# A change to a kernel

A Trainium2 kernel in raw Bass. Each change is traced through the code before it is run; then its result is given, and at the end why.

## The inputs

From the reference program:

~~~python
D_MODEL = 2048
BATCH = 1
SEQ = 512
DEPTH = 1
DEC_BATCH = 8
DEC_SEQ = 1
PAST_LEN = 2048
PAGE_SIZE = 128
MIX_WIDTH = D_MODEL
ATTN_WIDTH = MIX_WIDTH // 2
N_ATTN_HEADS = 8
DV = ATTN_WIDTH // N_ATTN_HEADS
DK = DV // 2
D_INNER = MIX_WIDTH - ATTN_WIDTH
SSM_HEADDIM = 64
N_SSM_HEADS = D_INNER // SSM_HEADDIM
N_GROUPS = 2
HEADS_PER_GROUP = N_SSM_HEADS // N_GROUPS
D_STATE = 128
CONV_W = 4
CONV_DIM = D_INNER + 2 * N_GROUPS * D_STATE
CHUNK = 128
Q_BLOCK = 128
D_FF = 4 * D_MODEL
PLE_DIM = 256
D_PROJ = 3 * ATTN_WIDTH + D_INNER + CONV_DIM + N_SSM_HEADS
NORM_EPS = 1e-6
SUBLN_EPS = 1e-5
kernel_name = "hymba_diffattn_ssd_step"
~~~

The reference program's inputs, by name, type and shape:

~~~text
x_prompt: float32 [1, 512, 2048]
x_sample: float32 [8, 1, 2048]
p_prompt: float32 [1, 1, 512, 256]
p_sample: float32 [1, 8, 1, 256]
cache_k: float32 [1, 160, 128, 8, 128]
cache_v: float32 [1, 160, 128, 8, 128]
page_table: int32 [8, 16]
state_ssm: float32 [1, 8, 16, 64, 128]
state_conv: float32 [1, 8, 3, 1536]
g_mix: float32 [1, 2048]
w_in: float32 [1, 2048, 5648]
lambda_q1: float32 [1, 64]
lambda_k1: float32 [1, 64]
lambda_q2: float32 [1, 64]
lambda_k2: float32 [1, 64]
w_subln: float32 [1, 128]
conv_w: float32 [1, 4, 1536]
conv_b: float32 [1, 1536]
dt_bias: float32 [1, 16]
a_log: float32 [1, 16]
d_skip: float32 [1, 16]
w_ssm_norm: float32 [1, 1024]
w_out: float32 [1, 2048, 2048]
g_ffn: float32 [1, 2048]
w_up: float32 [1, 2048, 8192]
w_down: float32 [1, 8192, 2048]
w_ple: float32 [1, 256, 2048]
w_ple_norm: float32 [1, 2048]
w_ple_gate: float32 [1, 2048, 2048]
g_final: float32 [2048]
~~~

## The kernel

This version passes the check below. Parts that the changes do not touch are left out, as marked.

~~~python
from contextlib import ExitStack
import concourse.bass as bass
from concourse import mybir
F32 = mybir.dt.float32
F32R = mybir.dt.float32r
I32 = mybir.dt.int32
ALU = mybir.AluOpType
ACT = mybir.ActivationFunctionType
AX = mybir.AxisListType.X
P = 128
D_MODEL = 2048
KT = D_MODEL // P
SEQ = 512
NB = 8
T = SEQ + NB
HALF = T // 2
QB = SEQ // P
PAST = 2048
PAGES = PAST // P
POOL = NB * PAGES + NB * PAGES // 4
AW = 1024
NH = 8
DK = 64
SCALE = DK ** -0.5
# ... lines 25 to 29 left out
CONV_DIM = 1536
CW = 4
CT = CONV_DIM // P
D_PROJ = 3 * AW + 1024 + CONV_DIM + NSH
D_FF = 4 * D_MODEL
CHUNKS = D_FF // 512
# ... lines 36 to 40 left out
TQ, TK, TV, TX = 0, 8, 16, 24
# ... lines 42 to 47 left out
SL_DT = 4 * 22
SL_OUT = SL_DT + 2
SL_MLP = SL_OUT + 32
SL_PLE = SL_MLP + 16 * CHUNKS
SL_GATE = SL_PLE + 8
SL_ALL = SL_GATE + 32
G_DT = 22
G_OUT = 23
G_MLP = G_OUT + 8
G_PLE = G_MLP + 10 * CHUNKS
G_GATE = G_PLE + 8
def at(c, k, i):
    return c if i is None else i * k + c
class Chain:
    def __init__(self, eng, sem):
        self.eng, self.sem, self.n = eng, sem, 0
# ... lines 64 to 67 left out
def build(nc, d, d_out):
    ctx = ExitStack()
    with ctx:
# ... lines 71 to 77 left out
        def sb(name, shape, dt, where, delta=0):
            return nc.alloc_sbuf_tensor_at(name, [P] + shape, dt, offset=off[where] + delta)[:]
        raw = sb("raw", [2, 1024], F32, "RAW")
        wh = sb("wh", [2, 1024], F32R, "WH")
        wl = sb("wl", [2, 1024], F32R, "WL")
        uh = sb("uh", [KT, T], F32R, "UH")
        ul = sb("ul", [KT, T], F32R, "UL")
        pj = sb("pj", [PT, T], F32, "PJ")
        G_MIX, G_FFN, G_PLN, G_SSM, G_SUB, G_CB = 0, 16, 32, 48, 56, 57
# ... lines 87 to 95 left out
        ident = const("ident", [P])
        ones = const("ones", [P])
        causal = const("causal", [P])
        rstd = const("rstd", [T])
        gcol = const("gcol", [G_CB + CT])
        cwcol = const("cwcol", [CW * CT])
        cst = const("cst", [CT, NB * 3])
        dtt = const("dtt", [T])
        lamc = const("lamc", [4, DK])
        lams = const("lams", [8])
        epsc = const("epsc", [2])
        ssx = const("ssx", [8])
        hcol = const("hcol", [4])
        rowm = const("rowm", [NB])
        nmx = const("nmx", [3, 2])
        sums = const("sums", [3, 2])
        ptab = const("ptab", [NB * PAGES], I32)
        rsum = const("rsum", [3, 2])
# ... lines 114 to 119 stand in the diff
        cstrow = sb("cstrow", [CONV_DIM], F32, "XX", 17408)
        kpage = sb("kpage", [4, AW], F32, "XX")
        sc = sb("sc", [NB, PAGES + 1, 16], F32, "XX", 16384)
        qbc = sb("qbc", [2, AW], F32, "XX", 25088)
        zst = sb("zst", [2, T], F32, "XX", 33280)
        qtok1 = sb("qtok1", [AW], F32, "XX", 33280)
        xsg = sb("xsg", [KT, NB], F32, "XX", 24576)
        vpage = [sb("vpage0", [4, AW], F32, "XX"), sb("vpage1", [4, AW], F32, "RAW")]
# ... lines 128 to 155 left out
            t = sb(name, shape, F32, "XX", mpos[0])
# ... lines 157 to 187 left out
        hT = pj[:, 0:KT, :]
        eT = pj[:, KT:2 * KT, :]
# ... lines 190 to 195 left out
        sq = sb("sq", [2, T], F32, "XX")
        tm = sb("tm", [2, T], F32, "XX", 4160)
# ... lines 198 to 203 left out
        ps = ctx.enter_context(nc.psum_tensor("ps", [P, 8, 512], F32))
        q_scr = nc.dram_tensor("q_scr", (NB, AW), F32, kind="Internal").ap()
        z_scr = nc.dram_tensor("z_scr", (8, P, T), F32, kind="Internal").ap()
        bc_scr = nc.dram_tensor("bc_scr", (NB, 4, NS), F32, kind="Internal").ap()
        names = {}
        def sem(name):
            names[name] = ctx.enter_context(nc.semaphore(name))
            return names[name]
        raw_landed = [sem("raw_landed0"), sem("raw_landed1")]
        hi_ready, lo_ready, w_used = sem("hi_ready"), sem("lo_ready"), sem("w_used")
# ... lines 214 to 222 stand in the diff
        s_qt, s_qtc, s_qscr, s_qbc = sem("q_turned"), sem("q_rows"), sem("q_stored"), sem("q_spread")
        s_pt = sem("page_table_landed")
        s_kp = [sem(f"k_landed{i}") for i in range(4)]
        s_km, s_kr = sem("k_multiplied"), sem("k_reduced")
        s_zst, s_zout = sem("z_staged"), sem("z_stored")
# ... lines 228 to 261 left out
        z_q, z_s, z_rt, z_o, z_h, z_l = (sem("gated_sq"), sem("gated_sum"), sem("gated_rms"),
                                        sem("gated_norm"), sem("mix_hi"), sem("mix_lo"))
        h_x, h_p, h_pt, h_pc = sem("x3_landed"), sem("p_landed"), sem("p_turned"), sem("p_hi")
        h_pl = sem("p_lo")
        h_e, h_q, h_a = sem("h_ready"), sem("sq_ready"), sem("sq_added")
# ... lines 267 to 273 stand in the diff
        def y_quarter(u):
            q, r_ = u // 4, u % 4
            n = P if q < QB else NB
            dst = yt[:, q] if q < QB else ys[0:NB]
            c0, c1 = r_ * 512, (r_ + 1) * 512
            return ps[0:n, Y_BANKS[u % 7], :], dst[:, c0:c1], ssx[0:n, q:q + 1], gfin[0:n, c0:c1]
# ... lines 280 to 285 left out
        halves = lambda ap: ap.rearrange("p (h n) -> p h n", h=2)
        GB = [0, 4]
        def bank_view(g, m):
            b = GB[g % 2] + 2 * m
            return ps[:, b:b + 2, 0:HALF]
        def group_view(g):
            b = GB[g % 2]
            return ps[:, b:b + 4, 0:HALF].rearrange("p (m h) n -> p m h n", h=2)
        @block.sync
        def _(sp):
            for q in range(QB):
                sp.dma_start(xt[:, q, :], d["x_prompt"][0, q * P:(q + 1) * P, :]).then_inc(s_x, 16)
            sp.dma_start(xs[0:NB, :], d["x_sample"][:, 0, :]).then_inc(s_xs, 16)
            def load(src, c, per=0, i=None, elems=1024, k=4):
                sp.wait_ge(lo_ready, at(c + 1, per, i))
                dst = raw[:, c % 2, 0:elems].rearrange("p (k n) -> p k n", k=k)
# ... lines 302 to 383 left out
            src = d["state_ssm"][0].rearrange("b h p n -> (h p) b n")
            dst = d_out["ssm_sample"][0].rearrange("b h p n -> (h p) b n")
# ... lines 386 to 450 left out
        def _(act):
            A = act.activation
            chain = Chain(act, act_step)
            act.sem_inc(s_zout, 16)
            vec = lambda name: d[name][0].rearrange("(t p) -> t p", p=P)
            act.dma_start(grow[G_MIX:G_MIX + 16], vec("g_mix")).then_inc(s_small, 16)
            act.dma_start(grow[G_FFN:G_FFN + 16], vec("g_ffn")).then_inc(s_small, 16)
            act.dma_start(grow[G_PLN:G_PLN + 16], vec("w_ple_norm")).then_inc(s_small, 16)
            act.dma_start(grow[G_SSM:G_SSM + 8], vec("w_ssm_norm")).then_inc(s_small, 16)
            act.dma_start(grow[G_SUB:G_SUB + 1], vec("w_subln")).then_inc(s_small, 16)
            act.dma_start(grow[G_CB:G_CB + CT], vec("conv_b")).then_inc(s_small, 16)
            act.dma_start(cwrow[0:CW * CT], d["conv_w"][0].rearrange("j (t p) -> (j t) p", p=P))\
                .then_inc(s_small, 16)
            act.dma_start(cstrow[0:NB * 3], d["state_conv"][0].rearrange("b j n -> (b j) n"))\
# ... lines 465 to 518 stand in the diff
            A(vstok[0:NB, :].rearrange("p (b n) -> p b n", b=2), ps[0:NB, 6:8, :], ACT.Copy).then_inc(s_vso, 1)
            for t in range(NH):
                for tok, b, turned, done in ((ktok, 2 * t % 4, s_kt, s_kto), (vtok, (2 * t + 1) % 4, s_vt, s_vto)):
                    act.wait_ge(turned, t + 1)
                    A(tok[:, :, t * P:(t + 1) * P], ps[:, b, :].rearrange("p (q n) -> p q n", q=QB),
                      ACT.Copy).then_inc(done, 1)
# ... lines 525 to 529 left out
            A(sc, sc, ACT.Exp, scale=SCALE).then_inc(s_dex, 1)
            UN = NH * QB
            def a_exp(u):
                n = (u % QB + 1) * P
                act.wait_ge(a_nm, u + 1)
                for c in range(2):
                    A(se[:, u % 3, c, 0:n], se[:, u % 3, c, 0:n], ACT.Exp, bias=nmx[:, u % 3, c:c + 1],
                      scale=SCALE, accum_out=sums[:, u % 3, c:c + 1]).then_inc(a_e, 1)
# ... lines 538 to 555 left out
            def a_tap(j):
# ... lines 557 to 560 left out
                A(yb[:, j % 3, 0:SEQ], pj[:, TX + j, 0:SEQ], ACT.Identity,
                  bias=gcol[:, G_CB + j:G_CB + j + 1],
                  scale=cwcol[:, 3 * CT + j:3 * CT + j + 1]).then_inc(c_i, 1)
# ... lines 564 to 641 left out
            def gated_root(g):
                act.wait_ge(z_s, g + 1)
                A(halves(tmp[:, g]), ps[:, 2 * g:2 * g + 2, 0:HALF], ACT.Sqrt, bias=epsc[:, 0:1],
                  scale=1.0 / 512).then_inc(z_rt, 1)
# ... lines 646 to 655 left out
            act.wait_ge(n_o, NH + 1)
            for t in range(NH):
                A(uh[:, t], pj[:, TQ + t, :], ACT.Copy).then_inc(z_h, 1)
# ... lines 659 to 664 left out
            for t in range(8):
                act.wait_ge(z_o, t + 1)
                A(uh[:, 8 + t], pj[:, TY + t, :], ACT.Copy).then_inc(z_h, 1)
            for k in range(2):
                act.wait_ge(h_pt, k + 1)
                A(ph[:, k, 0:SEQ], ps[:, 2 * k, :], ACT.Copy).then_inc(h_pc, 1)
                A(ph[:, k, SEQ:T], ps[:, 2 * k + 1, 0:NB], ACT.Copy).then_inc(h_pc, 1)
            def square(c, per, i):
                act.wait_ge(h_e, at(c + 1, per, i))
# ... lines 674 to 687 stand in the diff
                    .then_inc(h_rt, 1)
            def hidden(c, per, i, slot, m):
                act.wait_ge(m_t, at(2 * (c + 1), 2 * per, i))
                act.wait_ge(m_l, at(c + 1, per, i))
                chain(A(sq, tm, ACT.Square))
                A(hh[:, slot, 2 * m:2 * m + 2], sq, ACT.Copy).then_inc(m_q, 1)
# ... lines 694 to 714 left out
            up(SL_PLE - 22, 2 * CHUNKS - 2, 0, 0, None, 1)
            down(SL_PLE - 14, 0, None)
            def h_split(j):
                act.wait_ge(group_free, G_PLE - 8 + j + 3)
                A(uh[:, 2 * j:2 * j + 2], hT[:, 2 * j:2 * j + 2], ACT.Copy).then_inc(s_uh, 1)
            act.wait_ge(w_used, SL_PLE - 16 + 2)
            for j in range(1, 8):
                hi(SL_PLE - 6 + j)
# ... lines 723 to 763 stand in the diff
              scale=1.0 / D_MODEL).then_inc(h_rt, 1)
            act.wait_ge(y_s, 2)
            for q in range(QB + 1):
                act.wait_ge(y_t, 4 * q + 1)
                src, dst, rms, _ = y_quarter(4 * q)
                A(dst, src, ACT.Copy, scale=rms).then_inc(y_c, 1)
        @block.gpsimd
        def _(pool):
            step = Chain(pool, pool_step)
            pool.sem_inc(s_km, 1)
# ... lines 774 to 780 left out
            pool.affine_select(out=rowm[0:NB], in_=rowm[0:NB], compare_op=ALU.not_equal, fill=0.0, base=0,
                               pattern=[[-1, NB]], channel_multiplier=1).then_inc(s_const, 1)
            pool.memset(ones, 1.0).then_inc(s_const, 1)
            pool.memset(epsc[:, 0:1], EPS).then_inc(s_const, 1)
            pool.memset(epsc[:, 1:2], EPS_SUB).then_inc(s_const, 1)
# ... lines 786 to 845 left out
            pool.wait_ge(z_l, KT)
            step(pool.memset(acc, 0.0))
            pool.sem_inc(h_a, 1)
            def add_squares(c, per, i):
                pool.wait_ge(h_q, at(c + 1, per, i))
                step(pool.tensor_tensor(acc, acc, sq[:, 0], ALU.add))
                ins = pool.tensor_tensor(acc, acc, sq[:, 1], ALU.add)
                ins.then_inc(h_a, 1)
                pool.wait_ge(h_a, at(c + 2, per, i))
            n0 = step.n
# ... lines 856 to 858 left out
            step.n = n0 + 8
            pool.wait_ge(h_rt, 1)
            step(pool.memset(acc, 0.0))
            n0 = step.n
            with pool.Fori(0, 8) as i:
                step.n = i * 1 + n0
                add_squares(8, 1, i)
            step.n = n0 + 8
# ... lines 867 to 877 stand in the diff
                _, dst, _, gain = y_quarter(4 * q)
                pool.tensor_tensor(dst, dst, gain, ALU.mult).then_inc(y_p, 1)
        @block.tensor
        def _(pe):
            pe.sem_inc(w_used, 2)
            pe.sem_inc(s_vu, 2)
# ... lines 884 to 915 stand in the diff
                s = c % 2
                n = len(kts)
                for x, (k, xh, xl) in enumerate(kts):
                    for m in range(ms):
                        a = k * kstep + m * mstep
                        h_, l_ = wh[:, s, a:a + P], wl[:, s, a:a + P]
                        st, en = first and x == 0, last and x == n - 1
                        for f in range(2):
                            mm(ps[:, bank + 2 * m + f, 0:HALF], h_, xh[:, f * HALF:(f + 1) * HALF],
                               start=st, stop=False)
                            mm(ps[:, bank + 2 * m + f, 0:HALF], h_, xl[:, f * HALF:(f + 1) * HALF],
                               start=False, stop=False)
                        for f in range(2):
                            z = mm(ps[:, bank + 2 * m + f, 0:HALF], l_, xh[:, f * HALF:(f + 1) * HALF],
                                   start=False, stop=en)
                z.then_inc(w_used, 1)
            def group(n, g, per_n, per_g, i):
                pe.wait_ge(group_free, at(g + 1, per_g, i))
# ... lines 934 to 950 stand in the diff
                     j == 0, j == 1, GB[G_DT % 2], P)
            pe.wait_ge(group_free, G_OUT + 2)
            for base_t, b, out in ((TK, 4, s_rt3), (TV, 6, s_rt3)):
                for t in range(NH):
                    last = pe.transpose(ps[0:NB, b + t // 4, t % 4 * P:(t % 4 + 1) * P],
                                        pj[:, base_t + t, SEQ:T], ident)
# ... lines 957 to 1168 left out
            def residual(g, m0):
                for m in range(2):
                    col = (2 * m0 + m) * P
                    b = GB[g % 2] + 2 * m
                    for q in range(QB):
                        x_ = xt3[:, q, col:col + P]
                        lo_c, hi_c = q * P, (q + 1) * P
# ... lines 1176 to 1213 left out
            for j in range(4):
                pe.wait_ge(s_ul, KT + 4 * (j + 1))
                slab(SL_MLP + j, 0, None, [(k, uh[:, 4 * j + k], ul[:, 4 * j + k]) for k in range(4)], 2,
                     j == 0, j == 3, GB[G_MLP % 2], 256)
            pe.wait_ge(h_a, 9)
# ... lines 1219 to 1231 left out
            for g in range(8):
                pe.wait_ge(group_free, G_PLE + g + 1)
                slab(SL_PLE + g, 0, None, [(k, ph[:, k], pl[:, k]) for k in range(2)], 2, True, True,
                     GB[(G_PLE + g) % 2], 256)
            pe.wait_ge(s_ul, 2 * KT + 8)
            group(SL_GATE, G_GATE, 0, 0, None)
            pe.wait_ge(h_a, 17)
# ... lines 1239 to 1247 stand in the diff
                    pe.wait_ge(x_h, 8)
                if u == 3:
                    pe.wait_ge(x_h, 9)
                if u == 4:
                    pe.wait_ge(group_free, G_GATE + 10)
                    pe.wait_ge(h_a, 25)
                    for q in range(QB):
                        mm(ps[:, 0, q:q + 1], acc[:, q * P:(q + 1) * P], ones[:, 0:1], start=True, stop=True)
                    mm(ps[0:NB, 0, QB:QB + 1], acc[:, SEQ:T], ones[:, 0:1], start=True, stop=True).then_inc(h_s, 1)
# ... lines 1257 to 1264 left out
                for k in range(4):
                    kt = 4 * r_ + k
                    rows = hT[:, kt, q * P:(q + 1) * P] if q < QB else hT[:, kt, SEQ:T]
                    last = pe.transpose(out[:, k * P:(k + 1) * P], rows, ident)
                last.then_inc(y_t, 1)
        @block.vector
        def _(dve):
            tt, stt_, ts = dve.tensor_tensor, dve.scalar_tensor_tensor, dve.tensor_scalar
# ... lines 1273 to 1313 stand in the diff
            dve.wait_ge(s_lame, 1)
# ... lines 1315 to 1368 stand in the diff
            dve.wait_ge(s_kso, 1)
            link(tt(qtok[0:NB, :], qtok[0:NB, :], kstok[0:NB, :], ALU.mult))
            link(dve.tensor_reduce(sn[0:NB, :], qtok[0:NB, :].rearrange("p (c n) -> p c n", n=DK), AX, ALU.add))
            dve.wait_ge(s_dc, 12)
            dve.wait_ge(s_kr, 4 + NB * PAGES)
            scf = sc.rearrange("p b g c -> p b (g c)")
            link(tt(scf[:, :, 0:256], scf[:, :, 0:256],
# ... lines 1376 to 1380 left out
            dve.tensor_reduce(dm(dmx), by_head, AX, ALU.max).then_inc(s_dv, 1)
            dve.wait_ge(s_dp, 1)
            link(dve.tensor_reduce(dm1, ps[:, 7, 0:P], AX, ALU.max))
            ts(ddiag, ident, dm1[:, 0:1], -1.0, ALU.mult, ALU.mult).then_inc(s_dv, 1)
            dve.wait_ge(s_dp, 2)
            nb = dm(ps[:, 4, 0:P]).unsqueeze(2).to_broadcast([P, NB, PAGES + 1, 16])
            tt(sc, sc, nb, ALU.add).then_inc(s_dv, 1)
            dve.wait_ge(s_dex, 1)
            dve.tensor_reduce(dm(dmx), by_head, AX, ALU.add).then_inc(s_dv, 1)
# ... lines 1390 to 1458 left out
            X, E, U, L, M = [v[0:NSH] for v in sp5]
# ... lines 1460 to 1552 left out
            for c in range(QB):
                src = ps[:, 2 * (c % 2):2 * (c % 2) + 2, :]
                dst = sall[:, c].rearrange("p (b n) -> p b n", b=2)
# ... lines 1556 to 1594 left out
            def mix_low(src, dst, k):
                dve.wait_ge(z_h, k + 1)
                tt(ul[:, dst], pj[:, src, :], uh[:, dst].bitcast(F32), ALU.subtract).then_inc(z_l, 1)
            def gated_norm(g):
                for t in range(4 * g, 4 * g + 4):
                    y_ = pj[:, TY + t, :]
                    stt_(y_, y_, gcol[:, G_SSM + t:G_SSM + t + 1], tmp[:, g], ALU.mult, ALU.mult).then_inc(z_o, 1)
# ... lines 1602 to 1611 left out
            link(dve.reciprocal(tmp[:, 1], tmp[:, 1]))
            gated_norm(1)
            for t in range(8):
                mix_low(TY + t, 8 + t, 8 + t)
            for k in range(2):
                dve.wait_ge(h_pc, 2 * k + 2)
# ... lines 1618 to 1635 stand in the diff
                for m in range(2):
                    stt_(halves(tm[:, m]), bank_view(g, m), 0.0, halves(rstd), ALU.max, ALU.mult)\
                        .then_inc(m_t, 1)
                dve.wait_ge(m_t, at(2 * c + 2, 2 * per_c, i))
                dve.sem_inc(group_free, 1)
# ... lines 1641 to 1654 left out
            def down_add(n, g, j, per_n, i):
                dve.wait_ge(w_used, at(n + j + 1, per_n, i))
                x_ = hT[:, 2 * j:2 * j + 2].rearrange("p m (h n) -> p m h n", h=2)
                tt(x_, x_, group_view(g + j), ALU.add).then_inc(group_free, 1)
# ... lines 1659 to 1674 left out
            def h_split(j):
                dve.wait_ge(s_uh, 2 * KT + j + 1)
                tt(ul[:, 2 * j:2 * j + 2], hT[:, 2 * j:2 * j + 2], uh[:, 2 * j:2 * j + 2].bitcast(F32),
                   ALU.subtract).then_inc(s_ul, 1)
            for j in range(8):
                down_add(SL_PLE - 6, g + 10, j, 0, None)
                if j < 7:
                    lo(SL_PLE - 6 + j + 1)
                if j:
# ... lines 1684 to 1726 stand in the diff
            dve.wait_ge(y_s, 2)
            dve.wait_ge(y_g, 16)
            for u in range(4 * (QB + 1)):
                if u % 4:
                    dve.wait_ge(y_t, u + 1)
                    src, dst, rms, gain = y_quarter(u)
                    stt_(dst, src, rms, gain, ALU.mult, ALU.mult).then_inc(y_d, 1)
# ... lines 1734 to 1757 left out
~~~

## The check

Each version is built for the chip and then run in the instruction-level simulator with its race detector on. The run must end, and the outputs must be finite and agree with the reference within bounds. A version can fail by a data race, a semaphore race, a deadlock, NaN or inf, wrong values, a read of memory that it has not written, or a refusal by the build. The simulator fills memory that was never written with NaN and refuses most reads of bytes that still belong to an earlier tile.

## Change 1, to the kernel above

~~~diff
--- before.py
+++ after.py
@@ -114,6 +114,7 @@
         xt = sb("xt", [QB, D_MODEL], F32, "PJ")
         xs = sb("xs", [D_MODEL], F32, "PJ", 32768)
         junk = sb("junk", [D_MODEL], F32, "XX")
+        junk2 = sb("junk2", [D_MODEL], F32, "XX", 25088)
         rdiag = sb("rdiag", [QB, P], F32, "XX", 8192)
         grow = sb("grow", [P], F32, "XX", 16384)
         cwrow = sb("cwrow", [P], F32, "XX", 16896)
@@ -214,9 +215,9 @@
         group_free = sem("group_free")
         dve_step, act_step, pool_step = sem("dve_step"), sem("act_step"), sem("pool_step")
         s_x = sem("x_landed")
-        s_xs, s_small = sem("xs_landed"), sem("small_landed")
+        s_xs, s_small, s_rest = sem("xs_landed"), sem("gains_landed"), sem("small_rest_landed")
         s_const, s_gt, s_gc = sem("consts_ready"), sem("gain_turned"), sem("gain_copied")
-        s_ss, s_rt = sem("squares_summed"), sem("rstd_by_token")
+        s_sq, s_ss, s_rt = sem("squares_of_vector"), sem("squares_summed"), sem("rstd_by_token")
         s_rb, s_rd = sem("rstd_spread"), sem("rstd_copied")
         s_xT, s_uh, s_ul = sem("x_turned"), sem("u_hi"), sem("u_lo")
         s_xsT, s_us = sem("xs_turned"), sem("us_done")
@@ -267,7 +268,8 @@
         h_s, h_rt = sem("norm_sum"), sem("norm_root")
         m_t, m_q, m_l = sem("relu_scaled"), sem("hidden_hi"), sem("hidden_lo")
         p_e = sem("e_ready")
-        x_e, x_r, x_m, x_h = sem("gate_sigmoid"), sem("gate_scaled"), sem("gate_times_e"), sem("h_final")
+        x_i, x_m = sem("e_rstd_ready"), sem("e_scaled")
+        x_e, x_r, x_h = sem("gate_sigmoid"), sem("gate_times_e"), sem("h_final")
         y_g, y_s, y_t, y_c = sem("gfin_landed"), sem("y_rstd"), sem("y_turned"), sem("y_copied_act")
         y_p, y_d = sem("y_gained_pool"), sem("y_copied_dve")
         Y_BANKS = (4, 5, 6, 7, 1, 2, 3)
@@ -465,54 +467,50 @@
                 .then_inc(s_small, 16)
             for n, name in enumerate(("dt_bias", "a_log", "d_skip")):
                 act.dma_start(hcol[0:NSH, (0, 1, 3)[n]:(0, 1, 3)[n] + 1],
-                              d[name][0].rearrange("(h o) -> h o", o=1)).then_inc(s_small, 16)
+                              d[name][0].rearrange("(h o) -> h o", o=1)).then_inc(s_rest, 16)
             for n, name in enumerate(("lambda_q1", "lambda_k1", "lambda_q2", "lambda_k2")):
-                act.dma_start(lamc[:, n, :], d[name][0:1, :].to_broadcast([P, DK])).then_inc(s_small, 16)
-            def hi(c, per=0, i=None):
+                act.dma_start(lamc[:, n, :], d[name][0:1, :].to_broadcast([P, DK])).then_inc(s_rest, 16)
+            def hi(c, per=0, i=None, elems=1024):
                 act.wait_ge(raw_landed[c % 2], at(16 * (c // 2 + 1), 8 * per, i))
                 act.wait_ge(w_used, at(c + 1, per, i))
-                A(wh[:, c % 2], raw[:, c % 2], ACT.Copy).then_inc(hi_ready, 1)
+                A(wh[:, c % 2, 0:elems], raw[:, c % 2, 0:elems], ACT.Copy).then_inc(hi_ready, 1)
             act.wait_ge(s_x, 16 * QB)
-            for q in range(QB):
+            for q in range(2):
                 chain(A(junk, xt[:, q, :], ACT.Square, accum_out=ssx[:, q:q + 1]))
-            act.wait_ge(s_xs, 16)
-            chain(A(junk[0:NB], xs[0:NB, :], ACT.Square, accum_out=ssx[0:NB, 4:5]))
-            act.wait_ge(s_const, 4)
-            A(ssx[:, 0:4], ssx[:, 0:4], ACT.Sqrt, bias=epsc[:, 0:1], scale=1.0 / D_MODEL).then_inc(s_ss, 1)
-            A(ssx[0:NB, 4:5], ssx[0:NB, 4:5], ACT.Sqrt, bias=epsc[0:NB, 0:1], scale=1.0 / D_MODEL)\
-                .then_inc(s_ss, 1)
             act.wait_ge(s_gc, 2)
             for k in range(KT):
+                if k == 8:
+                    act.wait_ge(s_xs, 16)
+                    chain(A(junk[0:NB], xs[0:NB, :], ACT.Square, accum_out=ssx[0:NB, 4:5]))
+                    act.wait_ge(s_const, 4)
+                    act.wait_ge(s_sq, 2)
+                    A(ssx[:, 0:4], ssx[:, 0:4], ACT.Sqrt, bias=epsc[:, 0:1], scale=1.0 / D_MODEL).then_inc(s_ss, 1)
+                    A(ssx[0:NB, 4:5], ssx[0:NB, 4:5], ACT.Sqrt, bias=epsc[0:NB, 0:1], scale=1.0 / D_MODEL)\
+                        .then_inc(s_ss, 1)
                 act.wait_ge(s_xT, k + 1)
-                A(uh[:, k, 0:SEQ], ps[:, k % 4, :], ACT.Copy, scale=gcol[:, G_MIX + k:G_MIX + k + 1])\
+                A(uh[:, k, 0:SEQ], ps[:, 4 + k % 4, :], ACT.Copy, scale=gcol[:, G_MIX + k:G_MIX + k + 1])\
                     .then_inc(s_uh, 1)
                 if k == 1:
                     hi(0)
                 if k == 3:
                     hi(1)
+                if k == 11:
+                    hi(2)
+            hi(3)
             act.wait_ge(s_lam, 2)
             A(lams[:, 0:2], lams[:, 0:2], ACT.Exp).then_inc(s_lame, 1)
-            def hi8(c, i):
-                for j in range(8):
-                    hi(c + j, 8, i)
-            with act.Fori(0, 2) as i:
-                hi8(2, i)
-            act.wait_ge(s_qt, 1)
-            A(qtok1[0:NB, :].rearrange("p (b n) -> p b n", b=2), ps[0:NB, 0:2, :], ACT.Copy)\
-                .then_inc(s_qtc, 1)
-            act.wait_ge(s_qtc, 1)
-            act.dma_start(q_scr, qtok1[0:NB, :]).then_inc(s_qscr, 16)
-            with act.Fori(0, 4) as i:
-                hi8(18, i)
-            with act.Fori(0, 2) as i:
-                for m in range(2):
-                    for j in range(4):
-                        hi(50 + 4 * m + j, 8, i)
-                    act.wait_ge(s_zst, at(m + 1, 2, i))
-                    act.dma_start(z_scr[bass.ds(at(2 * m, 4, i), 2)].rearrange("t p n -> p t n"), zst)\
-                        .then_inc(s_zout, 16)
-            with act.Fori(0, 3) as i:
-                hi8(66, i)
+            for c in range(4, 90):
+                hi(c)
+                if c == 18:
+                    act.wait_ge(s_qt, 1)
+                    A(qtok1[0:NB, :].rearrange("p (b n) -> p b n", b=2), ps[0:NB, 4:6, :], ACT.Copy)\
+                        .then_inc(s_qtc, 1)
+                    act.wait_ge(s_qtc, 1)
+                    act.dma_start(q_scr, qtok1[0:NB, :]).then_inc(s_qscr, 16)
+                if c in (53, 57, 61, 65):
+                    m = (c - 53) // 4
+                    act.wait_ge(s_zst, m + 1)
+                    act.dma_start(z_scr[2 * m:2 * m + 2].rearrange("t p n -> p t n"), zst).then_inc(s_zout, 16)
             act.wait_ge(s_rt3, 1)
             A(kstok[0:NB, :].rearrange("p (b n) -> p b n", b=2), ps[0:NB, 4:6, :], ACT.Copy).then_inc(s_kso, 1)
             act.wait_ge(s_rt3, 2)
@@ -674,14 +672,23 @@
                 act.wait_ge(h_a, at(c + 1, per, i))
                 src = hT[:, bass.ds(at(2 * c, 2 * per, i), 2), :] if i is not None else hT[:, 2 * c:2 * c + 2, :]
                 A(sq, src, ACT.Square).then_inc(h_q, 1)
-            with act.Fori(0, 8) as i:
+            def u_hi(k):
+                A(uh[:, k], hT[:, k], ACT.Copy, scale=gcol[:, G_FFN + k:G_FFN + k + 1]).then_inc(s_uh, 1)
+            for g in range(7):
                 for j in range(4):
-                    hi(SL_OUT + 2 + j, 4, i)
-                square(0, 1, i)
-            for k in range(KT):
-                if k == 0:
-                    act.wait_ge(w_used, SL_MLP + 2)
-                A(uh[:, k], hT[:, k], ACT.Copy, scale=gcol[:, G_FFN + k:G_FFN + k + 1]).then_inc(s_uh, 1)
+                    hi(SL_OUT + 2 + 4 * g + j)
+                square(g, 0, None)
+            for j in range(4):
+                hi(SL_OUT + 30 + j)
+                if j < 3:
+                    for k in range(4 * j, 4 * j + 4):
+                        u_hi(k)
+            u_hi(12)
+            u_hi(13)
+            act.wait_ge(h_e, 8)
+            u_hi(14)
+            u_hi(15)
+            square(7, 0, None)
             def root(n):
                 act.wait_ge(h_s, n)
                 A(halves(rstd), ps[:, 0:2, 0:HALF], ACT.Sqrt, bias=epsc[:, 0:1], scale=1.0 / D_MODEL)\
@@ -723,41 +730,36 @@
                 h_split(j - 1)
             h_split(7)
             for g in range(8):
-                hi(SL_PLE + 2 + g)
+                if g < 6:
+                    hi(SL_PLE + 2 + g, elems=512)
+                else:
+                    hi(SL_PLE + 2 + g)
                 act.wait_ge(w_used, SL_PLE + g + 3)
                 act.wait_ge(h_a, 8 + g + 1)
                 if g == 0:
                     act.wait_ge(m_l, 2 * CHUNKS + 1)
                 A(sq.rearrange("p m (h n) -> p m h n", h=2), group_view(G_PLE + g), ACT.Square).then_inc(h_q, 1)
-            def gate(c, per, i):
-                act.wait_ge(w_used, at(SL_GATE + 4 * (c + 1) + 2, 4 * per, i))
-                act.wait_ge(x_h, at(c + 1, per, i))
+            def gate(c):
+                act.wait_ge(w_used, SL_GATE + 4 * (c + 1) + 2)
+                act.wait_ge(x_h, c + 1)
                 A(tm.rearrange("p m (h n) -> p m h n", h=2), group_view(G_GATE + c), ACT.Sigmoid).then_inc(x_e, 1)
-                act.wait_ge(x_e, at(c + 1, per, i))
+                act.wait_ge(x_e, c + 1)
                 act.sem_inc(group_free, 1)
-            def gate_sq(c, per, i):
-                act.wait_ge(x_h, at(c + 2, per, i))
-                act.wait_ge(h_a, at(16 + c + 1, per, i))
-                src = hT[:, bass.ds(at(2 * c, 2 * per, i), 2), :] if i is not None else hT[:, 2 * c:2 * c + 2, :]
-                A(sq, src, ACT.Square).then_inc(h_q, 1)
+            def gate_sq(c):
+                act.wait_ge(x_h, c + 2)
+                act.wait_ge(h_a, 16 + c + 1)
+                A(sq, hT[:, 2 * c:2 * c + 2, :], ACT.Square).then_inc(h_q, 1)
             for j in range(4):
                 hi(SL_GATE + 2 + j)
             root(2)
             act.wait_ge(p_e, 16)
-            with act.Fori(0, 3) as i:
-                for m in range(2):
-                    gate(m, 2, i)
-                    for j in range(2):
-                        hi(SL_GATE + 6 + 4 * m + j, 8, i)
-                    gate_sq(m, 2, i)
-                    for j in range(2, 4):
-                        hi(SL_GATE + 6 + 4 * m + j, 8, i)
-            for m in range(2):
-                gate(6 + m, 0, None)
-                if m == 0:
-                    hi(SL_ALL - 2)
-                    hi(SL_ALL - 1)
-                gate_sq(6 + m, 0, None)
+            for c in range(8):
+                gate(c)
+                for j in range(4):
+                    if SL_GATE + 6 + 4 * c + j < SL_ALL:
+                        hi(SL_GATE + 6 + 4 * c + j)
+                    if j == 1:
+                        gate_sq(c)
             act.wait_ge(h_s, 3)
             A(ssx[:, 0:QB], ps[:, 0, 0:QB], ACT.Sqrt, bias=epsc[:, 0:1], scale=1.0 / D_MODEL).then_inc(h_rt, 1)
             A(ssx[0:NB, QB:QB + 1], ps[0:NB, 0, QB:QB + 1], ACT.Sqrt, bias=epsc[0:NB, 0:1],
@@ -867,11 +869,19 @@
             pool.wait_ge(h_rt, 2)
             step(pool.memset(acc, 0.0))
             n0 = step.n
-            with pool.Fori(0, 8) as i:
-                pool.wait_ge(x_r, at(1, 1, i))
-                pool.tensor_tensor(tm, tm, eT[:, bass.ds(i * 2, 2), :], ALU.mult).then_inc(x_m, 1)
-                step.n = i * 1 + n0
-                add_squares(16, 1, i)
+            pool.wait_ge(x_i, 1)
+            for c in range(8):
+                if c == 0:
+                    for e in range(2):
+                        pool.tensor_tensor(eT[:, 2 * e:2 * e + 2, :], eT[:, 2 * e:2 * e + 2, :],
+                                           rstd.unsqueeze(1).to_broadcast([P, 2, T]), ALU.mult).then_inc(x_m, 1)
+                elif c < 7:
+                    e = c + 1
+                    pool.tensor_tensor(eT[:, 2 * e:2 * e + 2, :], eT[:, 2 * e:2 * e + 2, :],
+                                       rstd.unsqueeze(1).to_broadcast([P, 2, T]), ALU.mult).then_inc(x_m, 1)
+                step.n = n0 + c
+                add_squares(16 + c, 0, None)
+            step.n = n0 + 8
             pool.wait_ge(y_g, 16)
             for q in range(QB + 1):
                 pool.wait_ge(y_c, q + 1)
@@ -884,32 +894,28 @@
             pe.sem_inc(group_free, 2)
             mm = pe.matmul
             pe.wait_ge(s_const, 4)
-            pe.wait_ge(s_small, 16 * 15)
-            pe.transpose(ps[:, 4, 0:G_CB + CT], grow[0:G_CB + CT, :], ident[0:G_CB + CT, 0:G_CB + CT]).then_inc(s_gt, 1)
-            pe.transpose(ps[:, 5, 0:48], cwrow[0:48, :], ident[0:48, 0:48]).then_inc(s_gt, 1)
+            pe.wait_ge(s_small, 16 * 8)
+            pe.transpose(ps[:, 0, 0:G_CB + CT], grow[0:G_CB + CT, :], ident[0:G_CB + CT, 0:G_CB + CT]).then_inc(s_gt, 1)
+            pe.transpose(ps[:, 1, 0:48], cwrow[0:48, :], ident[0:48, 0:48]).then_inc(s_gt, 1)
             for t in range(CT):
-                last = pe.transpose(ps[:, 6, 24 * t:24 * t + 24], cstrow[0:24, t * P:(t + 1) * P],
+                last = pe.transpose(ps[:, 2, 24 * t:24 * t + 24], cstrow[0:24, t * P:(t + 1) * P],
                                     ident[0:24, 0:24])
             last.then_inc(s_gt, 1)
             pe.wait_ge(s_xs, 16)
             for k in range(KT):
-                last = pe.transpose(ps[:, 7, 8 * k:8 * k + 8], xs[0:NB, k * P:(k + 1) * P],
+                last = pe.transpose(ps[:, 3, 8 * k:8 * k + 8], xs[0:NB, k * P:(k + 1) * P],
                                     ident[0:NB, 0:NB])
             last.then_inc(s_xsT, 1)
             pe.wait_ge(s_x, 16 * QB)
-            for k in range(KT):
+            def turn_x(k):
                 if k >= 4:
                     pe.wait_ge(s_ul, k - 3)
                 for q in range(QB):
-                    last = pe.transpose(ps[:, k % 4, q * P:(q + 1) * P], xt[:, q, k * P:(k + 1) * P], ident)
+                    last = pe.transpose(ps[:, 4 + k % 4, q * P:(q + 1) * P], xt[:, q, k * P:(k + 1) * P], ident)
                 last.then_inc(s_xT, 1)
+            for k in range(8):
+                turn_x(k)
             pe.wait_ge(s_gc, 4)
-            pe.wait_ge(s_rt, 5)
-            for q in range(QB):
-                mm(ps[:, 4, q * P:(q + 1) * P], ones, rdiag[:, q, :], start=True, stop=True)
-            mm(ps[:, 5, 0:NB], ones[0:NB, :], junk[0:NB, 0:NB], start=True, stop=True).then_inc(s_rb, 1)
-            pe.wait_ge(s_rd, 2)
-            pe.wait_ge(s_ul, KT)
             pe.wait_ge(s_us, 1)
             def slab(c, per, i, kts, ms, first, last, bank, kstep, mstep=P):
                 pe.wait_ge(lo_ready, at(c + 3, per, i))
@@ -934,17 +940,36 @@
                 for j in range(4):
                     slab(n + j, per_n, i, [(k, uh[:, 4 * j + k], ul[:, 4 * j + k]) for k in range(4)], 2,
                          j == 0, j == 3, GB[g % 2], 256)
-            with pe.Fori(0, 2) as i:
-                group(0, 0, 8, 2, i)
-                group(4, 1, 8, 2, i)
-            pe.wait_ge(group_free, 6)
-            for t in range(NH):
-                last = pe.transpose(ps[0:NB, t // 4, t % 4 * P:(t % 4 + 1) * P], pj[:, TQ + t, SEQ:T], ident)
-            last.then_inc(s_qt, 1)
+            pe.wait_ge(group_free, 1)
+            for j in range(4):
+                pe.wait_ge(s_ul, 4 * (j + 1))
+                slab(j, 0, None, [(k, uh[:, 4 * j + k], ul[:, 4 * j + k]) for k in range(4)], 2,
+                     j == 0, j == 3, GB[0], 256)
+                if j < 2:
+                    for k in range(8 + 4 * j, 12 + 4 * j):
+                        turn_x(k)
+                if j == 2:
+                    pe.wait_ge(s_rt, 5)
+                    pe.wait_ge(s_ul, KT)
+                    for q in range(QB):
+                        mm(ps[:, 4, q * P:(q + 1) * P], ones, rdiag[:, q, :], start=True, stop=True)
+                    mm(ps[:, 5, 0:NB], ones[0:NB, :], junk[0:NB, 0:NB], start=True, stop=True).then_inc(s_rb, 1)
+            pe.wait_ge(s_rd, 2)
+            for g in range(1, 4):
+                group(4 * g, g, 0, 0, None)
+            pe.wait_ge(group_free, 5)
+            for j in range(4):
+                slab(16 + j, 0, None, [(k, uh[:, 4 * j + k], ul[:, 4 * j + k]) for k in range(4)], 2,
+                     j == 0, j == 3, GB[0], 256)
+                if j == 0:
+                    pe.wait_ge(group_free, 6)
+                    for t in range(NH):
+                        last = pe.transpose(ps[0:NB, 4 + t // 4, t % 4 * P:(t % 4 + 1) * P],
+                                            pj[:, TQ + t, SEQ:T], ident)
+                    last.then_inc(s_qt, 1)
             pe.wait_ge(s_qtc, 1)
-            with pe.Fori(0, 9) as i:
-                group(16, 4, 8, 2, i)
-                group(20, 5, 8, 2, i)
+            for g in range(5, 22):
+                group(4 * g, g, 0, 0, None)
             pe.wait_ge(group_free, G_DT + 1)
             for j in range(2):
                 slab(SL_DT + j, 0, None, [(k, uh[:, 8 * j + k], ul[:, 8 * j + k]) for k in range(8)], 1,
@@ -1239,9 +1264,8 @@
             norm_sum(G_GATE + 2, 2)
             pe.wait_ge(h_rt, 2)
             group(SL_GATE + 4, G_GATE + 1, 0, 0, None)
-            with pe.Fori(0, 3) as i:
-                group(SL_GATE + 8, G_GATE + 2, 8, 2, i)
-                group(SL_GATE + 12, G_GATE + 3, 8, 2, i)
+            for g in range(2, 8):
+                group(SL_GATE + 4 * g, G_GATE + g, 0, 0, None)
             for u in range(4 * (QB + 1)):
                 if u == 0:
                     pe.wait_ge(group_free, G_GATE + 9)
@@ -1273,41 +1297,52 @@
             link = Chain(dve, dve_step)
             dve.sem_inc(lo_ready, 2)
             dve.sem_inc(s_kr, 4)
-            def lo(c, per=0, i=None):
+            def lo(c, per=0, i=None, elems=1024):
                 dve.wait_ge(hi_ready, at(c + 1, per, i))
-                tt(wl[:, c % 2], raw[:, c % 2], wh[:, c % 2].bitcast(F32), ALU.subtract).then_inc(lo_ready, 1)
+                tt(wl[:, c % 2, 0:elems], raw[:, c % 2, 0:elems], wh[:, c % 2, 0:elems].bitcast(F32),
+                   ALU.subtract).then_inc(lo_ready, 1)
             dve.wait_ge(s_gt, 3)
-            dve.tensor_copy(gcol, ps[:, 4, 0:G_CB + CT]).then_inc(s_gc, 1)
-            dve.tensor_copy(cwcol, ps[:, 5, 0:48]).then_inc(s_gc, 1)
-            dve.tensor_copy(cst, ps[:, 6, 0:288].rearrange("p (t n) -> p t n", t=CT)).then_inc(s_gc, 1)
+            dve.tensor_copy(gcol, ps[:, 0, 0:G_CB + CT]).then_inc(s_gc, 1)
+            dve.tensor_copy(cwcol, ps[:, 1, 0:48]).then_inc(s_gc, 1)
+            dve.tensor_copy(cst, ps[:, 2, 0:288].rearrange("p (t n) -> p t n", t=CT)).then_inc(s_gc, 1)
             dve.wait_ge(s_xsT, 1)
             dve.wait_ge(s_gc, 3)
-            xs_T = ps[:, 7, 0:P].rearrange("p (k n) -> p k n", k=KT)
+            xs_T = ps[:, 3, 0:P].rearrange("p (k n) -> p k n", k=KT)
             g_bcast = gcol[:, G_MIX:G_MIX + KT].unsqueeze(2).to_broadcast([P, KT, NB])
             link(tt(xsg, xs_T, g_bcast, ALU.mult))
             link(dve.tensor_copy(uh[:, :, SEQ:T], xsg))
             tt(ul[:, :, SEQ:T], xsg, uh[:, :, SEQ:T].bitcast(F32), ALU.subtract).then_inc(s_us, 1)
             ts(gcol[:, G_SUB:G_SUB + 1], gcol[:, G_SUB:G_SUB + 1], 1.0 - LAM_INIT, None, ALU.mult)\
                 .then_inc(s_gc, 1)
-            dve.wait_ge(s_ss, 2)
-            link(dve.reciprocal(ssx[:, 0:4], ssx[:, 0:4]))
-            link(dve.reciprocal(ssx[0:NB, 4:5], ssx[0:NB, 4:5]))
-            for q in range(QB):
-                ts(rdiag[:, q, :], ident, ssx[:, q:q + 1], None, ALU.mult).then_inc(s_rt, 1)
-            ts(junk[0:NB, 0:NB], ident[0:NB, 0:NB], ssx[0:NB, 4:5], None, ALU.mult).then_inc(s_rt, 1)
+            dve.wait_ge(s_x, 16 * QB)
+            for q in range(2, QB):
+                if q > 2:
+                    dve.wait_ge(s_sq, 1)
+                dve.tensor_tensor_reduce(junk2, xt[:, q, :], xt[:, q, :], 1.0, 0.0, ALU.mult, ALU.add,
+                                         ssx[:, q:q + 1]).then_inc(s_sq, 1)
             for k in range(KT):
                 dve.wait_ge(s_uh, k + 1)
-                stt_(ul[:, k, 0:SEQ], ps[:, k % 4, :], gcol[:, G_MIX + k:G_MIX + k + 1],
+                stt_(ul[:, k, 0:SEQ], ps[:, 4 + k % 4, :], gcol[:, G_MIX + k:G_MIX + k + 1],
                      uh[:, k, 0:SEQ].bitcast(F32), ALU.mult, ALU.subtract).then_inc(s_ul, 1)
                 if k == 2:
                     lo(0)
-                if k == 4:
+                if k == 3:
                     lo(1)
+                if k == 8:
+                    dve.wait_ge(s_ss, 2)
+                    link(dve.reciprocal(ssx[:, 0:4], ssx[:, 0:4]))
+                    link(dve.reciprocal(ssx[0:NB, 4:5], ssx[0:NB, 4:5]))
+                    for q in range(QB):
+                        ts(rdiag[:, q, :], ident, ssx[:, q:q + 1], None, ALU.mult).then_inc(s_rt, 1)
+                    ts(junk[0:NB, 0:NB], ident[0:NB, 0:NB], ssx[0:NB, 4:5], None, ALU.mult).then_inc(s_rt, 1)
+                if k == 11:
+                    lo(2)
+            lo(3)
             dve.wait_ge(s_rb, 1)
             dve.tensor_copy(rstd[:, 0:SEQ], ps[:, 4, :]).then_inc(s_rd, 1)
             dve.tensor_copy(rstd[:, SEQ:T], ps[:, 5, 0:NB]).then_inc(s_rd, 1)
             dve.wait_ge(s_rd, 2)
-            dve.wait_ge(s_small, 16 * 15)
+            dve.wait_ge(s_rest, 16 * 7)
             for n in range(2):
                 dve.tensor_tensor_reduce(lamc[:, 2 * n, :], lamc[:, 2 * n, :], lamc[:, 2 * n + 1, :], 1.0, 0.0,
                                          ALU.mult, ALU.add, lams[:, n:n + 1]).then_inc(s_lam, 1)
@@ -1315,54 +1350,36 @@
             link(tt(lams[:, 2:3], lams[:, 1:2], lams[:, 0:1], ALU.subtract))
             link(ts(lams[:, 3:4], lams[:, 2:3], -LAM_INIT, None, ALU.add))
             r_b = halves(rstd).unsqueeze(1).to_broadcast([P, 2, 2, HALF])
-            def evac(g, per, i, dst):
-                dve.wait_ge(w_used, at(4 * (g + 1) + 2, 4 * per, i))
+            def evac(g, dst):
+                dve.wait_ge(w_used, 4 * (g + 1) + 2)
                 tt(dst.rearrange("p m (h n) -> p m h n", h=2), group_view(g), r_b, ALU.mult)\
                     .then_inc(group_free, 1)
-            def keys(b0, i, j):
-                for pg in range(2 * j, 2 * j + 2):
-                    dve.wait_ge(s_km, at(16 * b0 + pg + 2, 16, i))
-                    dve.tensor_reduce(sc[:, bass.ds(at(b0, 1, i), 1), pg, :],
-                                      kpage[:, pg % 4].rearrange("p (c n) -> p c n", n=DK).unsqueeze(1),
-                                      AX, ALU.add).then_inc(s_kr, 1)
-            def tiles(c, k, i):
-                return pj[:, bass.ds(at(c, k, i), 2), :]
-            with dve.Fori(0, 2) as i:
-                for j in range(8):
-                    lo(2 + j, 8, i)
-                    if j % 4 == 3:
-                        evac(j // 4, 2, i, tiles(2 * (j // 4), 4, i))
-            with dve.Fori(0, 4) as i:
-                for j in range(8):
-                    lo(18 + j, 8, i)
-                    keys(0, i, j)
-                    if j % 4 == 3:
-                        evac(4 + j // 4, 2, i, tiles(8 + 2 * (j // 4), 4, i))
-            with dve.Fori(0, 2) as i:
-                for j in range(8):
-                    lo(50 + j, 8, i)
-                    keys(4, i, j)
-                    if j % 4 == 3:
-                        m = j // 4
-                        if m == 0:
-                            dve.wait_ge(s_zout, at(16, 32, i))
-                        else:
-                            dve.wait_ge(s_zout, at(32, 32, i))
-                        dve.wait_ge(w_used, at(4 * (12 + m + 1) + 2, 8, i))
-                        tt(zst.rearrange("p m (h n) -> p m h n", h=2), group_view(m), r_b, ALU.mult)\
+            def keys(pg):
+                dve.wait_ge(s_km, pg + 2)
+                dve.tensor_reduce(sc[:, pg // PAGES, pg % PAGES, :],
+                                  kpage[:, pg % 4].rearrange("p (c n) -> p c n", n=DK), AX, ALU.add)\
+                    .then_inc(s_kr, 1)
+            for c in range(88):
+                if c >= 2:
+                    lo(2 + c)
+                if 16 <= c < 80:
+                    keys(2 * (c - 16))
+                    keys(2 * (c - 16) + 1)
+                if c % 4 == 3:
+                    g = c // 4
+                    if g < 4:
+                        evac(g, pj[:, TQ + 2 * g:TQ + 2 * g + 2])
+                    elif g < 12:
+                        evac(g, pj[:, TK + 2 * (g - 4):TK + 2 * (g - 4) + 2])
+                    elif g < 16:
+                        dve.wait_ge(s_zout, 16 * (g - 11))
+                        dve.wait_ge(w_used, 4 * (g + 1) + 2)
+                        tt(zst.rearrange("p m (h n) -> p m h n", h=2), group_view(g), r_b, ALU.mult)\
                             .then_inc(s_zst, 1)
-                        dve.wait_ge(s_zst, at(m + 1, 2, i))
+                        dve.wait_ge(s_zst, g - 11)
                         dve.sem_inc(group_free, 1)
-            with dve.Fori(0, 2) as i:
-                for j in range(8):
-                    lo(66 + j, 8, i)
-                    keys(6, i, j)
-                    if j % 4 == 3:
-                        evac(16 + j // 4, 2, i, tiles(24 + 2 * (j // 4), 4, i))
-            for j in range(8):
-                lo(82 + j)
-                if j % 4 == 3:
-                    evac(20 + j // 4, 0, None, pj[:, 32 + 2 * (j // 4):34 + 2 * (j // 4), :])
+                    else:
+                        evac(g, pj[:, TX + 2 * (g - 16):TX + 2 * (g - 16) + 2])
             dve.wait_ge(w_used, SL_OUT + 2)
             tt(halves(dtt[0:NSH]), ps[0:NSH, 0:2, 0:HALF], halves(rstd[0:NSH]), ALU.mult).then_inc(group_free, 1)
             dve.wait_ge(s_qre, 16)
@@ -1618,18 +1635,23 @@
                 tt(pl[:, k, 0:SEQ], ps[:, 2 * k, :], ph[:, k, 0:SEQ].bitcast(F32), ALU.subtract).then_inc(h_pl, 1)
                 tt(pl[:, k, SEQ:T], ps[:, 2 * k + 1, 0:NB], ph[:, k, SEQ:T].bitcast(F32), ALU.subtract)\
                     .then_inc(h_pl, 1)
+            def u_lo(k):
+                dve.wait_ge(s_uh, KT + k + 1)
+                stt_(ul[:, k], hT[:, k], gcol[:, G_FFN + k:G_FFN + k + 1], uh[:, k].bitcast(F32),
+                     ALU.mult, ALU.subtract).then_inc(s_ul, 1)
             for g in range(8):
                 for j in range(4):
                     lo(SL_OUT + 2 + 4 * g + j)
+                    if g == 7 and j < 3:
+                        for k in range(4 * j, 4 * j + 4):
+                            u_lo(k)
                 dve.wait_ge(w_used, SL_OUT + 4 * (g + 1) + 2)
                 dve.tensor_copy(hT[:, 2 * g:2 * g + 2].rearrange("p m (h n) -> p m h n", h=2),
                                 group_view(G_OUT + g)).then_inc(h_e, 1)
                 dve.wait_ge(h_e, g + 1)
                 dve.sem_inc(group_free, 1)
-            for k in range(KT):
-                dve.wait_ge(s_uh, KT + k + 1)
-                stt_(ul[:, k], hT[:, k], gcol[:, G_FFN + k:G_FFN + k + 1], uh[:, k].bitcast(F32),
-                     ALU.mult, ALU.subtract).then_inc(s_ul, 1)
+            for k in range(12, KT):
+                u_lo(k)
             dve.sem_inc(m_l, 1)
             def relu(n, g, c, per_n, per_c, i):
                 dve.wait_ge(w_used, at(n, per_n, i))
@@ -1684,43 +1706,41 @@
                     h_split(j - 1)
             h_split(7)
             for g in range(8):
-                lo(SL_PLE + 2 + g)
-                dve.wait_ge(h_q, 8 + g + 1)
+                if g < 6:
+                    lo(SL_PLE + 2 + g, elems=512)
+                else:
+                    lo(SL_PLE + 2 + g)
+                dve.wait_ge(w_used, SL_PLE + g + 3)
                 for m in range(2):
                     k = 2 * g + m
                     ts(halves(eT[:, k]), bank_view(G_PLE + g, m), gcol[:, G_PLN + k:G_PLN + k + 1], None,
                        ALU.mult).then_inc(p_e, 1)
                 dve.wait_ge(p_e, 2 * (g + 1))
+                dve.wait_ge(h_q, 8 + g + 1)
                 dve.sem_inc(group_free, 1)
             lo(SL_GATE + 2)
             lo(SL_GATE + 3)
             dve.sem_inc(x_h, 1)
-            def gate_scale(c, per, i):
-                dve.wait_ge(x_e, at(c + 1, per, i))
-                tt(tm, tm, rstd.unsqueeze(1).to_broadcast([P, 2, T]), ALU.mult).then_inc(x_r, 1)
-            def gate_add(c, per, i):
-                dve.wait_ge(x_m, at(c + 1, per, i))
-                x_ = hT[:, bass.ds(at(2 * c, 2 * per, i), 2), :] if i is not None else hT[:, 2 * c:2 * c + 2, :]
-                tt(x_, x_, tm, ALU.add).then_inc(x_h, 1)
+            def gate_e(c):
+                dve.wait_ge(x_e, c + 1)
+                dve.wait_ge(x_m, c + 1)
+                tt(tm, tm, eT[:, 2 * c:2 * c + 2, :], ALU.mult).then_inc(x_r, 1)
+            def gate_add(c):
+                dve.wait_ge(x_r, c + 1)
+                tt(hT[:, 2 * c:2 * c + 2, :], hT[:, 2 * c:2 * c + 2, :], tm, ALU.add).then_inc(x_h, 1)
             lo(SL_GATE + 4)
             lo(SL_GATE + 5)
             dve.wait_ge(h_rt, 2)
-            link(dve.reciprocal(rstd, rstd))
-            with dve.Fori(0, 3) as i:
-                for m in range(2):
-                    lo(SL_GATE + 6 + 4 * m, 8, i)
-                    gate_scale(m, 2, i)
-                    lo(SL_GATE + 7 + 4 * m, 8, i)
-                    gate_add(m, 2, i)
-                    for j in range(2, 4):
-                        lo(SL_GATE + 6 + 4 * m + j, 8, i)
-            for m in range(2):
-                if m == 0:
-                    lo(SL_ALL - 2)
-                gate_scale(6 + m, 0, None)
-                if m == 0:
-                    lo(SL_ALL - 1)
-                gate_add(6 + m, 0, None)
+            dve.reciprocal(rstd, rstd).then_inc(x_i, 1)
+            for c in range(8):
+                lo_c = SL_GATE + 6 + 4 * c
+                if lo_c < SL_ALL:
+                    lo(lo_c)
+                gate_e(c)
+                gate_add(c)
+                for j in range(1, 4):
+                    if lo_c + j < SL_ALL:
+                        lo(lo_c + j)
             dve.wait_ge(h_rt, 4)
             dve.reciprocal(ssx[:, 0:QB], ssx[:, 0:QB]).then_inc(y_s, 1)
             dve.reciprocal(ssx[0:NB, QB:QB + 1], ssx[0:NB, QB:QB + 1]).then_inc(y_s, 1)
~~~

### Trace

1. The hunks in order.
 - `junk2` is added at XX 25088.
 - `s_small` is split into 8 + 7 loads (`s_rest`). `s_sq`, `x_i` and a new role for `x_m` are added.
 - ACT: `hi` takes `elems`. Two of the four squares move to DVE. x is turned through banks 4-7. `hi` is unrolled over 4..89, with the q copy at c=18 and z stores at 53, 57, 61, 65.
 - ACT: `u_hi` is interleaved with the last OUT slabs. PLE `hi` uses 512 elements. The gate loop is unrolled.
 - Pool: multiplies `eT` by `rstd` in place.
 - PE: small transposes go to banks 0-3. `turn_x` is mixed with slabs 0-3. q is turned after slab 16.
 - DVE: two sums, moved reciprocals, unrolled `evac`/`keys`, early `u_lo`, PLE scaling without the leading `h_q` wait, and `gate_e`.

2. Space at `junk2`. It covers 25088..33280. `xsg` is 24576..25088, `zst`/`qtok1` start at 33280, and `cstrow` ends at 23552. Among the printed allocations only `qbc` shares the bytes, and it is filled from q, long after DVE's sums. Nothing printed overlaps it in time.

3. Small loads. `s_small` counts five vectors after G_MIX's group (MIX, FFN, PLN, SSM, SUB, CB make six), plus `cwrow` and `cstrow`: 8, matching `16 * 8`. `s_rest` counts 3 + 4 = 7, matching `16 * 7`. Any other waiter on `s_small` would stand in left-out lines.

4. Sums of squares. ACT writes `ssx` columns 0 and 1 through `chain`. DVE writes 2 and 3, with `s_sq` 1 then 2 and a wait between them for `junk2`. ACT's Sqrt stands behind `act.wait_ge(s_sq, 2)`. All four columns are written before the read.

5. Does the start deadlock? PE turns k=0..7; k=4 needs `s_ul` 1, k=7 needs 4. ACT runs `hi(0)` after k=1 and `hi(1)` after k=3; these need `w_used` 1 and 2, and the initial value is 2. Slab 0 needs `lo_ready` 3, which is 2 plus `lo(0)`. PE then turns 8..11 (`s_ul` 5..8). Slab 1 needs `lo_ready` 4. PE turns 12..15 (`s_ul` 9..12).
 DVE at k=8 waits `s_ss` 2, which ACT raises before its own `uh[8]`. ACT `hi(2)` after k=11 needs `w_used` 3, slab 0. Slab 2 needs `lo(2)`, which DVE runs after k=11. Then `s_rt` 5 and `s_ul` 16 are reachable, because all of x is already turned. `lo(3)` follows the loop and gives slab 3 its 6. No cycle.

6. Banks at the start. Banks 0-3 are read by DVE before `s_us`/`s_gc` 4, and PE waits for both before slab 0. Bank 4 is reused for k=8 behind `s_ul` 5, so k=4 is done. The `rstd` matmuls into 4 and 5 follow `s_ul` 16, and group 1 follows `s_rd` 2. `evac(0)` overwrites `xt` after `w_used` 6, slab 3; every turn precedes that slab, and ACT's and DVE's sums precede `s_ss`.

7. q at slab 16. PE waits `group_free` 5 (three evacuations + 2), runs slab 16, waits 6 and turns q into banks 4, 5. DVE at c=15 runs `lo(17)`, whose `hi(17)` needs `w_used` 18, slab 15, and then `evac(3)`. ACT's `hi(18)` needs `w_used` 19, slab 16, before the `s_qt` wait. Does SP issue load 18 only after `s_qscr`? Those lines are left out; the printed ones show no cycle. Group 5 is behind `s_qtc`.

8. Middle and end. `keys` at c=16 takes pages 0, 1; at c=48 pages 64, 65; at c=79 pages 126, 127, each with `s_km` pg+2. g=12 waits `s_zout` 16 (the initial value), g=15 waits 64. ACT sends m=0..3. `evac(21)` writes tiles 34, 35. `lo` ends at 89, as does `hi`.

9. Does early `u_hi` overwrite operands of OUT? `hi(SL_OUT+30)` waits `w_used` SL_OUT+31, so slab SL_OUT+28 is done. By `group`'s mapping that slab reads `uh[0:4]`, exactly what is written next. The next pairs are slab 29 with 4..7 and slab 30 with 8..11; `hi(+33)` means slab 31 is done before 12..15. `hT` 0..13 is covered by `square(6)`'s `h_e` 7, and 14, 15 by `h_e` 8. `u_lo` follows each through `s_uh`. DVE's `lo(+33)` does not depend on `h_e` 8, so no cycle. The OUT calls themselves are left out.

10. PLE at 512 elements: the slab reads k*256 + m*128 + 128, at most 512. Slabs +2..+7 are the short ones and +8 on are full. Agreed.

11. PLE reads. Previously DVE's `wait_ge(h_q, 8 + g + 1)` preceded the scaling. Now only `w_used` SL_PLE+g+3 does, so the matmul is complete. ACT's Square of `group_view(G_PLE + g)` and DVE's `ts` of `bank_view` can read the same bank together. The bytes are only read, so no value order is at stake, and `group_free` still follows both `p_e` and `h_q`. The Trainium skill's PSUM page says that on silicon ScalarE-read against VectorE-read in one bank × quadrant also raises a collision. Whether the simulator's detector reports two reads is not shown, so this stays open as the main risk.

12. Gate. `x_i` follows the reciprocal, which follows DVE's `p_e` wait of 16, so Pool's operands are ready and in SBUF. Pool scales e=0, 1, then e=c+1 for c=1..6: `x_m` reaches 8. `gate_e(7)` needs 8. Pool at c blocks on `h_q` 17+c, which needs `gate_add(c)`, which needs `x_m` c+1, already issued. `tm` is rewritten only after `x_h` c+1, the previous add. `h_a` ends at 25.

13. Gate slabs. ACT at c runs `hi` +6+4c and +7+4c before `gate_sq(c)`. They need slabs +4+4c and +5+4c, whose `lo` finished the trip before. Group c+1 needs only gate(c-1) freed. For c=6 the last two slabs are 30 and 31; c=7 has none and still squares at j=1. This closes.

14. Weighing. Counts, bank reuse and operand lifetimes close on the printed lines. The riskiest rewritten data is `uh` during the last OUT group, closed by `hi`'s `w_used` wait. The remaining doubt is the pair of unordered same-bank reads in step 11, which changes no value; a data race report is the next likeliest outcome. The forecast is a pass, with moderate confidence.

Verdict before the run: it passes the check (chance of passing: 62 in 100).

### Result

The version failed with a data race.

~~~text
PsumBankConflict: PSUM bank conflict (core 0): DVE READ(ps) and the earlier Activation READ(ps) both use PSUM bank 4, partitions 0-31, and nothing orders them: the earlier instruction is Activation instruction #806 and engine DVE is only synchronized with Activation instructions through #805.
Prior Instruction I-4896 : ACT Activation wait:S[hidden_lo]>=33 out=[dt.float32@sq_152_set:[[1040, 128], [1, 1040]]] in=[dt.float32@ps_set+2048:[[4096, 128], [512, 4], [1, 260]], 0, 1, 0] func=ActivationFunctionType.Square  update:S[sq_ready]++1
Current Instruction I-30245 : DVE TensorScalarPtr wait:S[w_used]>=381 out=[dt.float32@pj_54_set+8320:[[18720, 128], [1, 520]]] in=[dt.float32@ps_set+2048:[[4096, 128], [512, 2], [1, 260]], dt.float32@gcol_59_set+32:[[69, 128], [1, 1]]] op0=AluOpType.mult reverse0=False op1=AluOpType.bypass reverse1=False apply_transpose=False is_tensor_scalar_addr=False is_scalar_tensor_tensor=False is_tensor_tensor_scan=False negate_second_output=False  update:S[e_ready]++1
~~~

## Trying a fix

Step 11 found it: the DVE `ts` (TensorScalarPtr, `w_used` >= 381) and ACT's Square (instruction #806, updating `sq_ready`) both read PSUM bank 4, partitions 0-31, unordered. The repair puts DVE's existing `h_q` wait before `ts`; `h_q` already implies ACT's `w_used` wait.

~~~diff
--- before.py
+++ after.py
@@ -1711,5 +1711,5 @@
                 else:
                     lo(SL_PLE + 2 + g)
-                dve.wait_ge(w_used, SL_PLE + g + 3)
+                dve.wait_ge(h_q, 8 + g + 1)
                 for m in range(2):
                     k = 2 * g + m
@@ -1717,5 +1717,4 @@
                        ALU.mult).then_inc(p_e, 1)
                 dve.wait_ge(p_e, 2 * (g + 1))
-                dve.wait_ge(h_q, 8 + g + 1)
                 dve.sem_inc(group_free, 1)
             lo(SL_GATE + 2)
~~~

Each PLE Square completes before DVE reads its banks, and `group_free` still follows both reads. ACT's Square needs `w_used`, `h_a` and, once, `m_l`, none of which depends on this `ts`, so no cycle arises. No count changes. The remaining risk is a fault hidden behind this one, in the unrolled gate loop or the final norm; `x_m`, `x_r`, `x_h` and `h_a` close there on the printed lines. Chance of passing: 87 in 100.

The patched version passed the check.

The run confirms that no fault remains behind this one in the simulator; the patched version was not run on a chip. The patch cures the fault: each Square ends before DVE reads banks of its group. It gives up the change's overlap in this loop, including DVE scaling one half of the group while ACT squares the other. No run tested any other hunk alone.

## Why change 1 failed

Any two engines' accesses to one PSUM bank and quadrant need an order, two reads included. The message states the rule, and the Trainium skill's PSUM page agrees: colliding reads by ScalarE and VectorE end with status 1004 and mostly return wrong data. On a chip, results would be at risk whenever the reads overlap in time (not run). Before the change, `dve.wait_ge(h_q, 8 + g + 1)` stood before the `ts` pair.

The trace in hindsight. Step 11 found the exact pair, then let it go. It assumed "The bytes are only read, so no value order is at stake", and step 14 repeated that the pair "changes no value". The PSUM page that step 11 itself cites says colliding readers mostly get wrong data, so that reason was false for a chip.

It also left open whether the checker reports two reads, and still forecast a pass. The diff showed the deciding move: the `h_q` wait, which in the passing kernel stood before `for m in range(2):`, now stands behind `dve.wait_ge(p_e, 2 * (g + 1))`. The patched version moves it back. With a missing order established and no line closing it, a failure by a data race should have ranked above a pass.

Step 3's count is loosely worded but sound: five vectors after G_MIX's make six, and six vectors plus `cwrow` and `cstrow` make the 8 it reports.

To carry over. When a wait between two engines moves past a PSUM access, check that their accesses to every bank and quadrant both touch are still ordered. Two reads of one bank count as a conflict too.
